# A change to a kernel

A Trainium2 kernel in Tile. Each change is traced through the code before it is run; then its result is given, and at the end why.

## The inputs

From the reference program:

~~~python
D_MODEL = 1024
BATCH = 1
SEQ = 256
DEPTH = 2
CHUNK = 64
Q_BLOCK = 128
NORM_EPS = 1e-6
POOL_WIDTH = D_MODEL // 4
POOL_GROUPS = 4
POOL_GROUP_DIM = POOL_WIDTH // POOL_GROUPS
POOL_WINDOWS = (2, 4, 8, 16)
CONV_WIDTH = D_MODEL // 4
CONV_K = 3
SGU_WIDTH = D_MODEL // 4
SGU_GROUPS = 4
SGU_GROUP_DIM = SGU_WIDTH // SGU_GROUPS
SGU_SEG = 128
DIFF_HEADS = 4
DIFF_QK_DIM = 64
DIFF_V_DIM = 2 * DIFF_QK_DIM
ATTN_WIDTH = DIFF_HEADS * DIFF_V_DIM
REL_BUCKETS = 32
REL_MAX_DIST = 128
N_SOFTMAX_MAPS = 2 * DIFF_HEADS
N_BRANCH = 4
D_FF = 2816
N_EXPERTS = 8
TOP_K = 2
D_FF_EXPERT = 3584
N_DENSE = (DEPTH + 1) // 2
N_MOE = DEPTH // 2
OFF_POOL = 0
OFF_CONV = OFF_POOL + POOL_WIDTH
OFF_SGU = OFF_CONV + 3 * CONV_WIDTH
OFF_ATTN = OFF_SGU + 2 * SGU_WIDTH
OFF_GATE = OFF_ATTN + 3 * ATTN_WIDTH
IN_COLS = OFF_GATE + N_BRANCH * D_MODEL
kernel_name = "hybrid_pool_conv_sgu_diffattn_moe"
~~~

The reference program's inputs, by name, type and shape:

~~~text
x: float32 [1, 256, 1024]
rel_bias: float32 [32, 8]
norm1_g: float32 [2, 1024]
w_in: float32 [2, 1024, 7168]
pool_w: float32 [2, 4, 64, 64]
pool_scale: float32 [2, 256]
conv_w: float32 [2, 3, 256]
sgu_ln_g: float32 [2, 256]
sgu_w: float32 [2, 4, 128, 128]
sgu_b: float32 [2, 4, 128]
q_norm_g: float32 [2, 64]
k_norm_g: float32 [2, 64]
diff_lambda: float32 [2, 4, 64]
subln_g: float32 [2, 128]
w_branch_pool: float32 [2, 256, 1024]
w_branch_conv: float32 [2, 256, 1024]
w_branch_sgu: float32 [2, 256, 1024]
w_branch_attn: float32 [2, 512, 1024]
w_out: float32 [2, 1024, 1024]
norm2_g: float32 [2, 1024]
ffn_w_gate_up: float32 [1, 1024, 5632]
ffn_w_down: float32 [1, 2816, 1024]
router_w: float32 [1, 1024, 8]
moe_w_gate_up: float32 [1, 8, 1024, 7168]
moe_w_down: float32 [1, 8, 3584, 1024]
~~~

## The kernel

This version passes the check below. Parts that the changes do not touch are left out, as marked.

~~~python
import math
from contextlib import ExitStack
import numpy as np
import concourse.bass as bass
import concourse.tile as tile
from concourse import mybir
from concourse._compat import with_exitstack
F32 = mybir.dt.float32
F32R = mybir.dt.float32r
I32 = mybir.dt.int32
U32 = mybir.dt.uint32
AF = mybir.ActivationFunctionType
OP = mybir.AluOpType
AX = mybir.AxisListType
S = 256
D = 1024
# ... lines 17 to 22 left out
NE = 8
EPS = 1e-6
NEG = -1e30
# ... lines 26 to 29 left out
def trunk(ctx: ExitStack, tc: tile.TileContext, x, rel_bias, norm1_g, w_in, pool_w, pool_scale,
# ... lines 31 to 35 left out
    mm = nc.tensor.matmul
    V = nc.vector
    A = nc.scalar
    const = ctx.enter_context(tc.tile_pool(name="const", bufs=1))
    rawp = ctx.enter_context(tc.tile_pool(name="raw", bufs=RAW_BUFS))
    hlp = ctx.enter_context(tc.tile_pool(name="hl", bufs=HL_BUFS))
    psm = ctx.enter_context(tc.tile_pool(name="psm", bufs=4, space=bass.MemoryType.PSUM))
    dram = ctx.enter_context(tc.tile_pool(name="scratch", bufs=1, space=bass.MemoryType.DRAM))
# ... lines 44 to 51 left out
    for l in range(2):
        def gates(b):
            return [cols(w_in[l], OFF_GATE + b * D + 256 * i) for i in range(4)]
        def projection(w):
            return [rows(w[l], 256 * i) for i in range(w.shape[1] // 256)]
# ... lines 57 to 85 left out
    raw = {}
    def prep(u):
# ... lines 88 to 91 left out
            raw[i] = rawp.tile([128, a, c], F32, tag="raw", name="raw")
# ... lines 93 to 101 left out
        A.copy(h, t)
        V.tensor_sub(lo, t, h.bitcast(F32))
        ready[u] = (h, lo)
    def nxt():
# ... lines 106 to 110 left out
        return ready.pop(u)
    def mm3(o, lh, ll, rh, rl, start, stop):
        mm(o, lh, rh, start=start, stop=False, skip_group_check=True)
        mm(o, lh, rl, start=False, stop=False, skip_group_check=True)
        mm(o, ll, rh, start=False, stop=stop, skip_group_check=True)
    loaded = {"set": None}
    TANH_SETS = ("exp_and_others", "gelu_and_others", "silu_and_others")
    def act_set(*names):
        if loaded["set"] not in names:
            A.preload_act_table_set(names[0])
# ... lines 121 to 123 left out
    def bank(tag="mm"):
        return (psm if tag == "mm" else psa["p"]).tile([128, 512], F32, tag=tag, name=tag)
    vrow = const.tile([128, 128], F32, name="vrow")
    nc.gpsimd.memset(vrow, 0.0)
    A.dma_start(vrow[0:16], norm1_g.rearrange("l (k p) -> (l k) p", p=128))
    A.dma_start(vrow[16:32], norm2_g.rearrange("l (k p) -> (l k) p", p=128))
    A.dma_start(vrow[32:36], pool_scale.rearrange("l (k p) -> (l k) p", p=128))
    A.dma_start(vrow[36:48], conv_w.rearrange("l j (k p) -> (l j k) p", p=128))
    A.dma_start(vrow[48:50], subln_g)
    for h in range(2):
        A.dma_start(vrow[50:52, h * 64:h * 64 + 64], q_norm_g)
        A.dma_start(vrow[52:54, h * 64:h * 64 + 64], k_norm_g)
    jp = const.tile([128, 128], F32, name="jp")
    nc.gpsimd.iota(jp, pattern=[[1, 128]], base=0, channel_multiplier=-1,
                   allow_small_or_imprecise_dtypes=True)
    ident = const.tile([128, 128], F32, name="ident")
    V.tensor_scalar(ident, jp, 0.0, None, op0=OP.is_equal)
    ones = const.tile([128, 128], F32, name="ones")
    V.memset(ones, 1.0)
    epsc = const.tile([128, 1], F32, name="epsc")
    V.memset(epsc, EPS)
    hT = const.tile([128, KT, S], F32, name="hT")
    cv = const.tile([128, 128], F32, name="cv")
    g2c = cv[:, 24:32]
    dense = ExitStack()
    dw = dense.enter_context(tc.tile_pool(name="dense", bufs=1))
    psa["p"] = dense.enter_context(tc.tile_pool(name="psa", bufs=4, space=bass.MemoryType.PSUM))
    xt = dw.tile([128, 2, D], F32, tag="merged", name="xt")
    x2 = x[0].rearrange("(i p) d -> p i d", p=128)
    for i in range(2):
        nc.sync.dma_start(xt[:, i], x2[:, i])
    for i in range(2):
        for half in range(2):
            ps = bank()
            for j in range(4):
                nc.tensor.transpose(ps[:, j * 128:j * 128 + 128],
                                    xt[:, i, (half * 4 + j) * 128:(half * 4 + j + 1) * 128], ident)
            V.tensor_copy(hT[:, half * 4:half * 4 + 4, i * 128:i * 128 + 128],
                          ps.rearrange("p (k t) -> p k t", k=4))
# ... lines 163 to 178 stand in the diff
        return ps.rearrange("p (n t) -> p n t", n=2)
    def newton(r, r0, v, t):
# ... lines 181 to 196 stand in the diff
    def norm_in(b, g):
        for k in (2 * b, 2 * b + 1):
            A.activation(xh[:, k], hT[:, k], AF.Copy, scale=g[:, k:k + 1])
            V.scalar_tensor_tensor(xl[:, k], hT[:, k], g[:, k:k + 1], xh[:, k].bitcast(F32),
                                   op0=OP.mult, op1=OP.subtract)
    def norm_sq():
        for b in range(4):
            sqs[b] = work(b)
            A.activation(sqs[b], hT[:, 2 * b:2 * b + 2], AF.Square)
# ... lines 206 to 221 stand in the diff
            for kk in range(4):
                k = half * 4 + kk
                for n in range(2):
                    c = slice(n * 128, n * 128 + 128)
                    mm3(ps[:, n * S:n * S + S], h[:, kk, c], lo[:, kk, c], xh[:, k], xl[:, k],
                        k == 0 and n == 0, k == KT - 1)
    def tm_block(ps):
        for half in range(2):
            h, lo = nxt()
            for kk in range(4):
# ... lines 232 to 236 left out
    def row_block(accs, yh, yl, k0, first, last, hook=None):
        def part(b, k, w):
            for n in range(2):
                c = slice((2 * b + n) * 128, (2 * b + n + 1) * 128)
                mm3(accs[b][:, n * S:n * S + S], w[0][:, 0, c], w[1][:, 0, c], yh[:, k0 + k], yl[:, k0 + k],
                    first and n == 0 and k == 0, last and k == 1)
        w = [nxt(), nxt()]
        for b in range(4):
            for k in range(2):
                part(b, k, w[k])
            if hook:
                hook(b)
    for b in range(4):
        norm_in(b, cv[:, 0:8])
    norm_sq()
    bias = dw.tile([128, 8, 256], F32, name="bias")
    def make_bias():
        oneh = dw.tile([32, 384], F32, tag="at", name="oneh")
# ... lines 255 to 262 stand in the diff
        ps = bank()
        mm(ps[0:8, :384], rbt, oneh, start=True, stop=True)
        vb = dw.tile([8, 384], F32, tag="e", name="vb")
        V.tensor_copy(vb, ps[0:8, :384])
        sc = dram.tile([8, 384], F32, name="relb")
        nc.gpsimd.dma_start(sc, vb)
        tmp = dw.tile([128, 8, 256], F32, tag="merged", name="brev")
        for m in range(8):
# ... lines 271 to 282 stand in the diff
        g1 = cv[:, l * 8:l * 8 + 8]
        psc = cv[:, 32 + 2 * l:34 + 2 * l]
        cw = cv[:, 36 + 6 * l:42 + 6 * l]
        small = {}
        def loads():
            pw = dw.tile([128, 2, 128], F32, name="pw")
            nc.gpsimd.memset(pw, 0.0)
            for t in range(2):
                for s in range(2):
                    nc.gpsimd.dma_start(pw[s * 64:s * 64 + 64, t, s * 64:s * 64 + 64], pool_w[l, 2 * t + s])
            sw = dw.tile([128, 4, 128], F32, name="sw")
            nc.gpsimd.dma_start(sw, sgu_w[l].rearrange("g p q -> p g q"))
            lg = dw.tile([128, 256], F32, name="lg")
            nc.gpsimd.dma_start(lg, bass.AP(tensor=sgu_ln_g.tensor, offset=sgu_ln_g.offset + l * 256,
                                            ap=[[0, 128], [1, 256]]))
            sb = dw.tile([128, 2, 128], F32, name="sb")
            for t in range(2):
                for s in range(2):
                    nc.gpsimd.dma_start(sb[s * 64:s * 64 + 64, t],
                                        bass.AP(tensor=sgu_b.tensor,
                                                offset=sgu_b.offset + (l * 4 + 2 * t + s) * 128,
                                                ap=[[0, 64], [1, 128]]))
            dl = dw.tile([128, 4, 64], F32, name="dl")
            nc.gpsimd.dma_start(dl, bass.AP(tensor=diff_lambda.tensor, offset=diff_lambda.offset + l * 256,
                                            ap=[[0, 128], [64, 4], [1, 64]]))
            small.update(pw=pw, sw=sw, lg=lg, sb=sb, dl=dl)
        def prepare():
            dl = small["dl"]
            pr = dw.tile([128, 2, 64], F32, name="dlp")
            sm = dw.tile([128, 2], F32, name="dls")
            lam = dw.tile([128, 1], F32, name="lam")
            V.tensor_mul(pr, dl[:, 0:4:2], dl[:, 1:4:2])
            V.tensor_reduce(sm, pr, axis=AX.X, op=OP.add)
            act_set(LN_EXP, "exp_and_others")
            A.activation(sm, sm, AF.Exp)
            V.scalar_tensor_tensor(lam, sm[:, 0:1], lam_init, sm[:, 1:2], op0=OP.add, op1=OP.subtract)
            qg = dw.tile([128, 1], F32, name="qg")
            V.tensor_scalar(qg, cv[:, 50 + l:51 + l], 0.125, None, op0=OP.mult)
            sg = dw.tile([128, 1], F32, name="sg")
            V.tensor_scalar(sg, cv[:, 48 + l:49 + l], 1.0 - lam_init, None, op0=OP.mult)
            small.update(lam=lam, qg=qg, sg=sg)
        def sgu_weights():
            ps = bank()
            for g in range(4):
                nc.tensor.transpose(ps[:, g * 128:g * 128 + 128], small["sw"][:, g], ident)
            wt = dw.tile([128, 4, 128], F32, name="wt")
            V.tensor_copy(wt, ps.rearrange("p (g q) -> p g q", g=4))
            nc.gpsimd.affine_select(wt, wt, pattern=[[0, 4], [1, 128]], compare_op=OP.is_ge, fill=0.0,
                                    base=0, channel_multiplier=-1)
            small["wt"] = wt
        q = dw.tile([128, 8, S], F32, name="q")
        va = dw.tile([128, 2, 512], F32, name="va")
# ... lines 335 to 361 stand in the diff
        att = {}
        halves = ((0, 256), (256, 384))
        def att_s(h, m):
            def f():
                if m == 0:
                    att[h] = (dw.tile([128, 2, 384], F32, tag="e", name="e"),
                              dw.tile([128, 2, 2], F32, tag="mx", name="mx", bufs=2),
                              dw.tile([128, 2, 2], F32, tag="sm", name="sm", bufs=2))
                e, mx, sm = att[h]
                ps = bank()
                r = slice(m * 64, m * 64 + 64)
                mm(ps[:, 0:256], q[r, h, 128:256], q[r, 4 + h, :], start=True, stop=True)
                mm(ps[:, 256:384], q[r, h, 0:128], q[r, 4 + h, 0:128], start=True, stop=True)
                V.tensor_add(e[:, m, 0:256], ps[:, 0:256], bias[:, 2 * h + m])
                V.tensor_add(e[:, m, 256:384], ps[:, 256:384], bias[:, 2 * h + m, 128:256])
                act_set("exp_and_others")
                for i, (a, z) in enumerate(halves):
                    V.tensor_reduce(mx[:, m, i:i + 1], e[:, m, a:z], axis=AX.X, op=OP.max, negate=True)
                    A.activation(e[:, m, a:z], e[:, m, a:z], AF.Exp, bias=mx[:, m, i:i + 1],
                                 accum_out=sm[:, m, i:i + 1])
            return f
        def att_d(h):
            def f():
                e, mx, sm = att[h]
                V.reciprocal(sm, sm)
                V.tensor_scalar(sm[:, 1], sm[:, 1], small["lam"], None, op0=OP.mult)
                for i, (a, z) in enumerate(halves):
                    V.tensor_scalar(e[:, 1, a:z], e[:, 1, a:z], sm[:, 1, i:i + 1], None, op0=OP.mult)
                for i, (a, z) in enumerate(halves):
                    V.scalar_tensor_tensor(e[:, 0, a:z], e[:, 0, a:z], sm[:, 0, i:i + 1], e[:, 1, a:z],
                                           op0=OP.mult, op1=OP.subtract)
                att[h] = e
            return f
        def att_t(h):
            def f():
                e = att[h]
                ps = bank()
                for j, c in enumerate((256, 0, 128)):
                    nc.tensor.transpose(ps[:, j * 128:j * 128 + 128], e[:, 0, c:c + 128], ident)
                at = dw.tile([128, 384], F32, tag="at", name="at")
                A.copy(at, ps[:, :384])
                att[h] = at
# ... lines 404 to 430 stand in the diff
        def split(key, src):
            ys[key] = (dw.tile([128, 2, S], F32R, tag="ysh", name="ysh"),
                       dw.tile([128, 2, S], F32R, tag="ysl", name="ysl"))
            A.copy(ys[key][0], src)
            V.tensor_sub(ys[key][1], src, ys[key][0].bitcast(F32))
        def pool_evac(ps):
            for i, n in enumerate(("pa", "p2", "p4")):
                w[n] = work(i, 16)
                nc.gpsimd.memset(w[n][:, :, 0:16], 0.0)
            V.tensor_mul(w["pa"][:, :, 16:], v2(ps), bc2(rb))
        def pool_sums():
# ... lines 442 to 444 left out
            pd = w["pd"] = work(3)
            def take(part, t, src, win):
                V.tensor_mul(pd[part, t, 0:16], src[part, t, 16:32], count[part, t])
                V.scalar_tensor_tensor(pd[part, t, 16:], src[part, t, 32:], 1.0 / win, pa[part, t, 32:],
                                       op0=OP.mult, op1=OP.subtract)
            V.tensor_add(p2[:, :, 16:], pa[:, :, 16:], pa[:, :, 15:e - 1])
            take(lo, 0, p2, 2)
            V.tensor_add(p4[:, :, 16:], p2[:, :, 16:], p2[:, :, 14:e - 2])
            take(hi, 0, p4, 4)
            V.tensor_add(p2[:, 1, 16:], p4[:, 1, 16:], p4[:, 1, 12:e - 4])
            take(lo, 1, p2, 8)
            V.tensor_add(p4[:, 1, 16:], p2[:, 1, 16:], p2[:, 1, 8:e - 8])
            take(hi, 1, p4, 16)
            V.tensor_sub(pd[:, :, 0:16], pd[:, :, 0:16], pa[:, :, 16:32])
        def pool_mix():
            ps = bank()
# ... lines 461 to 476 stand in the diff
        def conv_mix():
            cc, cz = w["cc"], w["cz"]
            for t in range(2):
                V.tensor_scalar(cc[:, t], cz[:, t, 0:S], cw[:, t:t + 1], None, op0=OP.mult)
                V.scalar_tensor_tensor(cc[:, t], cz[:, t, 1:S + 1], cw[:, 2 + t:3 + t], cc[:, t],
                                       op0=OP.mult, op1=OP.add)
                V.scalar_tensor_tensor(cc[:, t], cz[:, t, 2:S + 2], cw[:, 4 + t:5 + t], cc[:, t],
                                       op0=OP.mult, op1=OP.add)
            V.tensor_mul(cc, cc, w["cb"])
        vs = dw.tile([128, 4, 2], F32, name="vs")
        def u_evac(ps):
            u = w["u"] = work(0)
            V.tensor_mul(u, v2(ps), bc2(rb))
            act_set("gelu_and_others")
            A.activation(u, u, AF.Gelu)
        def v_evac(ps):
# ... lines 493 to 499 stand in the diff
            V.tensor_scalar(vs[:, 0], vs[:, 0], 1.0 / 256, None, op0=OP.mult)
            s = work(2)
# ... lines 502 to 510 stand in the diff
            ps = bank()
            for t in range(2):
                for s in range(2):
                    g = 2 * t + s
                    for n in range(2):
                        mm(ps[s * 64:s * 64 + 64, t * S + n * 128:t * S + n * 128 + 128],
                           vn[:, n, g * 64:g * 64 + 64], small["wt"][:, g], start=True, stop=True)
            sv = work(3)
            for t in range(2):
                V.tensor_add(sv[:, t].rearrange("p (n q) -> p n q", n=2),
                             ps[:, t * S:t * S + S].rearrange("p (n q) -> p n q", n=2),
                             small["sb"][:, t:t + 1, :].to_broadcast([128, 2, 128]))
            V.tensor_mul(u, u, sv)
        acc = {}
        def project(yh, yl, n):
            acc["p"] = [bank("ac") for _ in range(4)]
            for j in range(n):
                row_block(acc["p"], yh, yl, 2 * j, j == 0, j == n - 1)
        def gate_evac(b, j):
# ... lines 530 to 546 stand in the diff
            V.tensor_sub(xl[:, 2 * j:2 * j + 2], m, xh[:, 2 * j:2 * j + 2].bitcast(F32))
# ... lines 548 to 593 stand in the diff
        for f in (pool_evac, conv_b, conv_c, conv_h):
            block(f)
        project(*ys["a"], 1)
        after()
        gates(0)
        block(u_evac)
        block(v_evac, tm_block)
        project(*ys["b"], 1)
        after()
        gates(1)
        project(*ys["c"], 1)
        after()
        gates(2)
        assert not side, side
        project(yd, ydl, 2)
        gates(3)
        for j in range(1, 4):
            merged_split(j)
        accs = [bank() for _ in range(4)]
        for j in range(4):
            row_block(accs, xh, xl, 2 * j, j == 0, j == 3, residual(accs, 0.5, done) if j == 3 else None)
    def residual(accs, scale, done):
        def f(b):
            V.scalar_tensor_tensor(hT[:, 2 * b:2 * b + 2], v2(accs[b]), scale, hT[:, 2 * b:2 * b + 2],
                                   op0=OP.mult, op1=OP.add)
            done(b)
# ... lines 620 to 624 left out
            if b == 3:
                norm_in(3, g)
                norm_sq()
        return done
    def ffn(done):
        n = D_FF // 256
        accs = [bank("ac") for _ in range(4)]
        act = {}
        for j in range(n + 1):
            if j < n:
# ... lines 635 to 648 stand in the diff
                al = dw.tile([128, 2, S], F32R, tag=("ysh", "ysl")[j % 2], name="al")
                A.copy(ah, tu)
                V.tensor_sub(al, tu, ah.bitcast(F32))
                act[j] = (ah, al)
            if j:
                row_block(accs, *act.pop(j - 1), 0, j == 1, j == n, residual(accs, 1.0, done) if j == n else None)
    token_mix(0, then_norm(cv[:, 16:24]))
    ffn(then_norm(cv[:, 8:16]))
    moe = ctx.enter_context(ExitStack())
    rwg = const.tile([128, KT, NE], F32, name="rwg")
    nc.gpsimd.dma_start(rwg, router_w[0].rearrange("(k p) e -> p k e", p=128))
    V.tensor_mul(rwg, rwg, g2c[:, :, None].to_broadcast([128, KT, NE]))
    iota8 = const.tile([128, NE], F32, name="iota8")
    nc.gpsimd.iota(iota8, pattern=[[1, NE]], base=0, channel_multiplier=0, allow_small_or_imprecise_dtypes=True)
    tri = const.tile([128, 128], F32, name="tri")
    V.tensor_scalar(tri, jp, 0.0, None, op0=OP.is_gt)
    slots = const.tile([128, 128], F32, name="slots")
    nc.gpsimd.iota(slots, pattern=[[1, 128]], base=0, channel_multiplier=0, allow_small_or_imprecise_dtypes=True)
    ssq = const.tile([128, 2, 2], F32, name="ssq")
    th = const.tile([128, 2, D], F32R, tag="xh", name="th")
    tl = const.tile([128, 2, D], F32R, tag="xl", name="tl")
    tok = {}
    def logits(b):
        if b == 0:
            tok["l"] = bank("ac")
        for k in (2 * b, 2 * b + 1):
            for i in range(2):
                mm(tok["l"][:, i * 8:i * 8 + 8], hT[:, k, i * 128:i * 128 + 128], rwg[:, k],
                   start=(i == 0 and k == 0), stop=(k == KT - 1), skip_group_check=True)
    def to_tokens(half):
        for i in range(2):
            ps = tok[half, i] = bank("ac" if i + 2 * half < 3 else "mm")
            for j in range(4):
                nc.tensor.transpose(ps[:, j * 128:j * 128 + 128],
                                    hT[:, half * 4 + j, i * 128:i * 128 + 128], ident)
    def tok_split(half, i):
        ps = tok.pop((half, i))
        c = slice(half * 512, half * 512 + 512)
        A.copy(th[:, i, c], ps)
        V.tensor_sub(tl[:, i, c], ps, th[:, i, c].bitcast(F32))
        s = dw.tile([128, 2, S], F32, tag=f"w{i}", name="tsq")
        A.activation(s.rearrange("p n t -> p (n t)"), ps, AF.Square, accum_out=ssq[:, half, i:i + 1])
# ... lines 691 to 701 left out
    lg = const.tile([128, 2, NE], F32, name="lg")
    V.tensor_copy(lg, tok["l"][:, 0:16].rearrange("p (i e) -> p i e", i=2))
    top = const.tile([128, 2, 8], F32, name="top")
    idx = const.tile([128, 2, 8], U32, name="idx")
    idf = const.tile([128, 2, 2], F32, name="idf")
    msk = const.tile([128, 2, 2, NE], F32, name="msk")
    M = const.tile([128, 2, NE], F32, name="M")
    for i in range(2):
        V.max(top[:, i], lg[:, i, 0:8])
        V.max_index(idx[:, i], top[:, i], lg[:, i, 0:8])
    V.tensor_copy(idf, idx[:, :, 0:2])
    for i in range(2):
        V.tensor_tensor(msk[:, i], iota8[:, None, :].to_broadcast([128, 2, NE]),
                        idf[:, i, :, None].to_broadcast([128, 2, NE]), op=OP.is_equal)
    V.tensor_add(M, msk[:, :, 0], msk[:, :, 1])
    pp = bank()
    tok_split(1, 0)
    mm(pp[:, 0:8], tri, M[:, 0], start=True, stop=False, skip_group_check=True)
    mm(pp[:, 8:16], ones, M[:, 0], start=False, stop=False, skip_group_check=True)
    mm(pp[:, 8:16], tri, M[:, 1], start=False, stop=True, skip_group_check=True)
    posm = const.tile([128, 2, NE], F32, name="posm")
    V.tensor_scalar(posm, M, -4096.0, 4096.0, op0=OP.mult, op1=OP.add)
# ... lines 724 to 726 left out
    md = moe.enter_context(tc.tile_pool(name="moe", bufs=1, reuse_waits="tile"))
    psy = moe.enter_context(tc.tile_pool(name="psy", bufs=2, space=bass.MemoryType.PSUM))
    sel = {}
    def one_hot(p, src):
        s = md.tile([128, 2, 256], F32R, tag="sel", name="sel", bufs=2)
# ... lines 732 to 737 left out
    def gather(p):
        s = sel[p]
        XH[p] = md.tile([128, KT, 256], F32R, tag="gxh", name="gxh", bufs=2)
        XL[p] = md.tile([128, KT, 256], F32R, tag="gxl", name="gxl", bufs=2)
        for kk in range(4):
            gather_part(p, kk)
    def gather_part(p, kk):
        s = sel[p]
        ps = bank()
        for n in range(2):
# ... lines 748 to 750 left out
            for i in range(2):
                mm(o, th[:, i, c], s[:, i], start=(n == 0 and i == 0), stop=False, skip_group_check=True)
                mm(o, tl[:, i, c], s[:, i], start=False, stop=(i == 1), skip_group_check=True)
        for n in range(2):
            k = 2 * kk + n
            o = ps[:, n * 256:n * 256 + 256]
            A.activation(XH[p][:, k], o, AF.Copy, scale=g2c[:, k:k + 1])
            V.scalar_tensor_tensor(XL[p][:, k], o, g2c[:, k:k + 1], XH[p][:, k].bitcast(F32),
                                   op0=OP.mult, op1=OP.subtract)
# ... lines 760 to 764 left out
    V.tensor_scalar(st[:, 0], st[:, 7], 1.0 / D, EPS, op0=OP.mult, op1=OP.add)
    act_set(LN_EXP)
    A.activation(st[:, 1], st[:, 0], AF.Ln)
    A.activation(st[:, 1], st[:, 1], AF.Exp, scale=-0.5)
    newton(st[:, 2], st[:, 1], st[:, 0], st[:, 3])
    V.tensor_sub(st[:, 4], top[:, :, 1], top[:, :, 0])
    V.tensor_mul(st[:, 4], st[:, 4], st[:, 2])
    A.activation(st[:, 4], st[:, 4], AF.Exp)
    V.tensor_scalar(st[:, 5], st[:, 4], 1.0, None, op0=OP.add)
    V.reciprocal(st[:, 5], st[:, 5])
    V.tensor_mul(st[:, 6], st[:, 4], st[:, 5])
    for i in range(2):
        V.tensor_copy(tab[:, i, :, 0], st[:, 2, i:i + 1].to_broadcast([128, NE]))
        V.tensor_scalar(tab[:, i, :, 1], msk[:, i, 0], st[:, 5, i:i + 1], None, op0=OP.mult)
        V.scalar_tensor_tensor(tab[:, i, :, 1], msk[:, i, 1], st[:, 6, i:i + 1], tab[:, i, :, 1],
                               op0=OP.mult, op1=OP.add)
    slot_rw = {}
    ST = {}
    def pair_meta(p):
        s = sel[p]
        sf = s.bitcast(F32)
        ps = psy.tile([128, 512], F32, tag="tr", name="tr")
        rw = md.tile([128, 2, 2], F32, tag="rw", name="rw", bufs=2)
        for a in range(2):
            for i in range(2):
                mm(ps[:, 2 * a:2 * a + 2], sf[:, i, a * 128:a * 128 + 128], tab[:, i, 2 * p + a],
                   start=(a == 0 and i == 0), stop=(i == 1), skip_group_check=True)
        V.tensor_copy(rw, ps[:, 0:4].rearrange("p (a c) -> p a c", a=2))
        ps = psy.tile([128, 512], F32, tag="tr", name="tr")
        for a in range(2):
            for i in range(2):
                nc.tensor.transpose(ps[:, a * 256 + i * 128:a * 256 + i * 128 + 128],
                                    sf[:, i, a * 128:a * 128 + 128], ident)
        t = md.tile([128, 2, 256], F32R, tag="selt", name="selt", bufs=2)
        A.copy(t, ps.rearrange("p (a t) -> p a t", a=2))
# ... lines 800 to 803 left out
    mm(pc[:, 0:8], ones, M[:, 0], start=True, stop=False)
    mm(pc[:, 0:8], ones, M[:, 1], start=False, stop=True)
# ... lines 806 to 809 left out
    h2 = md.tile([128, 2, D], F32, name="h2")
    acts = {}
    yacc = {}
    def up(e, meta=None):
# ... lines 814 to 816 left out
        for w in range(2):
            ps = bank()
# ... lines 819 to 824 left out
            if w == 0:
                if meta:
                    meta()
                tg = md.tile([128, 512], F32, tag="tg", name="tg", bufs=2)
                act_set("silu_and_others")
                A.activation(tg, ps, AF.Silu, scale=slot_rw[e][:, 0:1])
        ta = md.tile([128, 512], F32, tag="ta", name="ta", bufs=2)
        V.scalar_tensor_tensor(ta, res[1], slot_rw[e][:, 0:1], tg, op0=OP.mult, op1=OP.mult)
        return ta
    def flip_act(ta):
        ps = psy.tile([128, 512], F32, tag="tr", name="tr")
        for j in range(4):
            nc.tensor.transpose(ps[:, j * 128:j * 128 + 128], ta[:, j * 128:j * 128 + 128], ident)
        ah = md.tile([128, 4, 128], F32R, tag="ah", name="ah", bufs=2)
        al = md.tile([128, 4, 128], F32R, tag="al", name="al", bufs=2)
        A.copy(ah, ps.rearrange("p (j t) -> p j t", j=4))
        V.tensor_sub(al, ps.rearrange("p (j t) -> p j t", j=4), ah.bitcast(F32))
        return ah, al
    def down(e, j, ah, al):
        if j == 0:
            yacc[e] = [psy.tile([128, 512], F32, tag=f"y{n}", name="y", bufs=1) for n in range(2)]
# ... lines 846 to 852 left out
    def y_out(e):
        w = slot_rw[e][:, 1:2]
        yh = md.tile([128, D], F32R, tag="yh", name="yh")
        yl = md.tile([128, D], F32R, tag="yl", name="yl")
        for n in range(2):
            c = slice(n * 512, n * 512 + 512)
            A.activation(yh[:, c], yacc[e][n], AF.Copy, scale=w)
            V.scalar_tensor_tensor(yl[:, c], yacc[e][n], w, yh[:, c].bitcast(F32),
                                   op0=OP.mult, op1=OP.subtract)
        YS[e] = (yh, yl)
    def scatter(e, parts=(0, 1)):
        yh, yl = YS[e]
        for n in parts:
            for i in range(2):
                c = slice(n * 512, n * 512 + 512)
                ps = psy.tile([128, 512], F32, tag="tr", name="tr")
                mm(ps, ST[e][:, i * 128:i * 128 + 128], yh[:, c], start=True, stop=False)
                mm(ps, ST[e][:, i * 128:i * 128 + 128], yl[:, c], start=False, stop=True)
                V.tensor_add(h2[:, i, c], h2[:, i, c], ps)
    o2 = out[0].rearrange("(i p) d -> p i d", p=128)
    def experts(src):
        for i in range(NG + 1):
# ... lines 875 to 877 left out
            if i == 0 and src is posm:
                nc.gpsimd.tensor_add(h2, th.bitcast(F32), tl.bitcast(F32))
            if i:
                e1, j1 = divmod(i - 1, GE)
                down(e1, j1, *acts.pop(i - 1))
# ... lines 883 to 888 left out
            if e % 2 == 1 and e + 1 < NE and i < NG:
                p = e // 2 + 1
                if j == 2:
                    sel[p] = one_hot(p, src)
                    XH[p] = md.tile([128, KT, 256], F32R, tag="gxh", name="gxh", bufs=2)
                    XL[p] = md.tile([128, KT, 256], F32R, tag="gxl", name="gxl", bufs=2)
# ... lines 895 to 905 left out
    with tc.If(over > 128):
        expert_blocks()
        pos2 = md.tile([128, 2, NE], F32, name="pos2")
        V.tensor_scalar(pos2, posm, -128.0, None, op0=OP.add)
# ... lines 910 to 932 left out
def kernel(**inputs):
# ... lines 934 to 939 left out
    for name, a in given.items():
        a = np.ascontiguousarray(a)
        arrays[f"in_{name}_dram"] = a
        args.append(nc.dram_tensor(f"in_{name}_dram", a.shape, mybir.dt.from_np(a.dtype), kind="ExternalInput").ap())
    for i, (shape, dtype) in enumerate(_OUTS):
        args.append(nc.dram_tensor(f"out_{i}_dram", shape, mybir.dt.from_np(np.dtype(dtype)),
                                   kind="ExternalOutput").ap())
# ... lines 947 to 950 left out
~~~

## The check

Each version is built for the chip and then run in the instruction-level simulator with its race detector on. The run must end, and the outputs must be finite and agree with the reference within bounds. A version can fail by a data race, a semaphore race, a deadlock, NaN or inf, wrong values, a read of memory that it has not written, or a refusal by the build. The simulator fills memory that was never written with NaN and refuses most reads of bytes that still belong to an earlier tile. Tile gives a tile its slot at its first write; tiles of one tag take their slots in the order in which the code first writes them, while other ready work may be reordered; a deadlock over slots is found when the kernel is built.

## Change 1, to the kernel above

~~~diff
--- before.py
+++ after.py
@@ -163,16 +163,15 @@
     ps = bank()
     nc.tensor.transpose(ps[:, :128], vrow, ident)
     V.tensor_copy(cv, ps[:, :128])
-    bd64 = const.tile([128, 128], F32, name="bd64")
-    V.memset(bd64, 0.0)
-    V.memset(bd64[0:64, 0:64], 1.0)
-    V.memset(bd64[64:128, 64:128], 1.0)
+    pair = const.tile([128, 2], F32, name="pair")
+    V.memset(pair, 0.0)
+    V.memset(pair[0:64, 0:1], 1.0)
+    V.memset(pair[64:128, 1:2], 1.0)
     count = const.tile([128, 2, 16], F32, name="count")
     nc.gpsimd.dma_start(count, c_count)
     xh = const.tile([128, KT, S], F32R, tag="xh", name="xh")
     xl = const.tile([128, KT, S], F32R, tag="xl", name="xl")
     rb = dw.tile([128, S], F32, name="rb")
-    rtok = dw.tile([128, 2], F32, name="rtok")
     def bc2(t):
         return t[:, None, :].to_broadcast([128, 2, S])
     def v2(ps):
@@ -181,16 +180,24 @@
         V.scalar_tensor_tensor(t, v, -0.5, r0, op0=OP.mult, op1=OP.mult)
         V.tensor_mul(t, t, r0)
         V.scalar_tensor_tensor(r, t, 1.5, r0, op0=OP.add, op1=OP.mult)
-    def rstd(r, ss, n):
-        shape = list(r.shape)
-        v = dw.tile(shape, F32, tag="rv", name="rv")
-        y = dw.tile(shape, F32, tag="ry", name="ry")
-        t = dw.tile(shape, F32, tag="rt", name="rt")
-        V.tensor_scalar(v, ss, 1.0 / n, EPS, op0=OP.mult, op1=OP.add)
+    def rs_begin(name, ss, n, r2=None):
+        shape = list(ss.shape)
+        v = dw.tile(shape, F32, tag=f"rs_{name}_v", name=f"rs_{name}_v")
+        y = dw.tile(shape, F32, tag=f"rs_{name}_y", name=f"rs_{name}_y")
+        t = dw.tile(shape, F32, tag=f"rs_{name}_t", name=f"rs_{name}_t")
+        r = dw.tile(shape, F32, tag=f"rs_{name}_r", name=f"rs_{name}_r")
+        if r2 is None:
+            V.tensor_scalar(v, ss, 1.0 / n, EPS, op0=OP.mult, op1=OP.add)
+        else:
+            V.tensor_mul(v, ss, r2)
+            V.tensor_scalar(v, v, 1.0 / n, EPS, op0=OP.mult, op1=OP.add)
         act_set(LN_EXP)
         A.activation(y, v, AF.Ln)
         A.activation(y, y, AF.Exp, scale=-0.5)
-        newton(r, y, v, t)
+        return r, y, v, t
+    def rs_end(rs):
+        newton(*rs)
+        return rs[0]
     def work(i, pad=0):
         return dw.tile([128, 2, S + pad], F32, tag=f"w{i}", name=f"w{i}")
     sqs = {}
@@ -206,16 +213,19 @@
             if b % 2:
                 V.tensor_add(sqs[b], sqs[b], sqs[b - 1])
         V.tensor_add(sqs[3], sqs[3], sqs[1])
-    def norm_r():
-        ps = bank()
-        for n in range(2):
-            mm(ps[:, :S], ones, sqs[3][:, n], start=(n == 0), stop=(n == 1))
-        rstd(rb, ps[:, :S], D)
-    def norm_t():
+    nr = {}
+    def norm_a():
         ps = bank()
         for i in range(2):
-            mm(ps[:, i:i + 1], rb[0:1, i * 128:i * 128 + 128], ones[0:1, 0:1], start=True, stop=True)
-        V.tensor_copy(rtok, ps[:, :2])
+            for n in range(2):
+                mm(ps[:, i:i + 1], sqs[3][:, n, i * 128:i * 128 + 128], ones[:, 0:1], start=(n == 0), stop=(n == 1))
+        nr["rs"] = rs_begin("n", ps[:, 0:2], D)
+        nr["tok"] = rs_end(nr["rs"])
+    def norm_b():
+        ps = bank()
+        for i in range(2):
+            nc.tensor.transpose(ps[:, i * 128:i * 128 + 128], nr["tok"][:, i:i + 1].to_broadcast([128, 128]), ident)
+        V.tensor_copy(rb, ps[:, 0:S])
     def cm_block(ps):
         for half in range(2):
             h, lo = nxt()
@@ -255,8 +265,8 @@
         nc.gpsimd.dma_start(oneh, c_bucket)
         rbt = dw.tile([32, 8], F32, name="rbt")
         nc.gpsimd.dma_start(rbt, rel_bias)
-        flip = dw.tile([128, 128], F32, tag="o", name="flip")
-        jq = dw.tile([128, 128], F32, tag="osq", name="jq")
+        flip = dw.tile([128, 128], F32, tag="osq1", name="flip")
+        jq = dw.tile([128, 128], F32, tag="osq0", name="jq")
         nc.gpsimd.iota(jq, pattern=[[1, 128]], base=-127, channel_multiplier=1,
                        allow_small_or_imprecise_dtypes=True)
         V.tensor_scalar(flip, jq, 0.0, None, op0=OP.is_equal)
@@ -271,12 +281,14 @@
             src = bass.AP(tensor=sc.tensor, offset=sc.offset + m * 384, ap=[[1, 128], [1, 256]])
             nc.gpsimd.dma_start(tmp[:, m], src)
         return flip, tmp
-    def place_bias(flip, tmp):
-        for p in range(4):
+    def place_bias(p):
+        def f():
+            flip, tmp = flip_tmp
             ps = bank()
             mm(ps, flip, tmp[:, 2 * p:2 * p + 2].rearrange("p m k -> p (m k)"), start=True, stop=True)
-            V.tensor_copy(bias[:, 2 * p:2 * p + 2], ps.rearrange("p (m k) -> p m k", m=2))
-        V.memset(bias[0:64, :, 192:256], NEG)
+            A.copy(bias[:, 2 * p:2 * p + 2], ps.rearrange("p (m k) -> p m k", m=2))
+            nc.gpsimd.memset(bias[0:64, 2 * p:2 * p + 2, 192:256], NEG)
+        return f
     flip_tmp = make_bias()
     def token_mix(l, done):
         lam_init = 0.8 - 0.6 * math.exp(-0.3 * l)
@@ -335,27 +347,49 @@
         qsq = {}
         def qk_evac(b):
             def f(ps):
-                V.tensor_mul(q[:, 2 * b:2 * b + 2], v2(ps), bc2(rb))
-                s = work(b)
-                A.activation(s, q[:, 2 * b:2 * b + 2], AF.Square)
-                qsq[b] = s
-            return f
-        def qk_norm(b):
+                A.copy(q[:, 2 * b:2 * b + 2], v2(ps))
+                qsq[b] = work(b)
+                A.activation(qsq[b], v2(ps), AF.Square)
+            return f
+        def qk_ss(w):
             def f():
                 ps = bank()
-                for n in range(2):
-                    mm(ps[:, n * S:n * S + S], bd64, qsq[b][:, n], start=True, stop=True)
-                r = dw.tile([128, 512], F32, tag="rr", name="qr")
-                rstd(r, ps, 64)
-                g = small["qg"] if b < 2 else cv[:, 52 + l:53 + l]
-                V.scalar_tensor_tensor(q[:, 2 * b:2 * b + 2], q[:, 2 * b:2 * b + 2], g, v2(r),
-                                       op0=OP.mult, op1=OP.mult)
+                for t in range(4):
+                    for i in range(2):
+                        mm(ps[:, i * 8 + 2 * t:i * 8 + 2 * t + 2],
+                           qsq[2 * w + t // 2][:, t % 2, i * 128:i * 128 + 128], pair, start=True, stop=True)
+                r2 = dw.tile([128, 2], F32, name="r2")
+                V.tensor_mul(r2, nr["tok"], nr["tok"])
+                qsq["rs", w] = rs_begin("q", ps[:, 0:16].rearrange("p (i g) -> p i g", i=2), 64,
+                                        r2[:, :, None].to_broadcast([128, 2, 8]))
+            return f
+        def qk_r(w):
+            def f():
+                r = rs_end(qsq["rs", w])
+                V.tensor_mul(r, r, nr["tok"][:, :, None].to_broadcast([128, 2, 8]))
+                x = qsq["r", w] = dw.tile([128, 2, 8, 64], F32, tag="ot", name="rx")
+                for i in range(2):
+                    A.copy(x[:, i], r[:, i, :, None].to_broadcast([128, 8, 64]))
+            return f
+        def qk_norm(w):
+            def f():
+                g = small["qg"] if w == 0 else cv[:, 52 + l:53 + l]
+                r = qsq["r", w]
+                for b in (2 * w, 2 * w + 1):
+                    ps = bank()
+                    for n in range(2):
+                        t = 2 * (b - 2 * w) + n
+                        for i in range(2):
+                            nc.tensor.transpose(ps[:, n * S + i * 128:n * S + i * 128 + 128],
+                                                r[:, i, 2 * t:2 * t + 2].rearrange("p g c -> p (g c)"), ident)
+                    V.scalar_tensor_tensor(q[:, 2 * b:2 * b + 2], q[:, 2 * b:2 * b + 2], g, v2(ps),
+                                           op0=OP.mult, op1=OP.mult)
             return f
         def va_evac(b):
             def f(ps):
                 for i in range(2):
                     A.activation(va[:, i, b * 256:b * 256 + 256], ps[:, i * S:i * S + S], AF.Copy,
-                                 scale=rtok[:, i:i + 1])
+                                 scale=nr["tok"][:, i:i + 1])
             return f
         yd = dw.tile([128, 4, S], F32R, name="yd")
         ydl = dw.tile([128, 4, S], F32R, name="ydl")
@@ -404,27 +438,45 @@
             return f
         def att_o(h):
             def f():
+                if h == 0:
+                    att["o"] = dw.tile([128, 4, S], F32, tag="ot", name="ot")
+                ot = att["o"]
                 at = att[h]
                 ps = bank()
                 c = slice(h * 128, h * 128 + 128)
                 mm(ps[:, 0:256], va[:, 0, c], at[:, 0:256], start=True, stop=False, skip_group_check=True)
                 mm(ps[:, 128:256], va[:, 1, c], at[:, 256:384], start=False, stop=True, skip_group_check=True)
-                o = dw.tile([128, S], F32, tag="o", name="o")
-                s = dw.tile([128, S], F32, tag="osq", name="osq")
-                A.copy(o, ps[:, :S])
+                s = dw.tile([128, S], F32, tag=f"osq{h % 2}", name="osq")
+                A.copy(ot[:, h], ps[:, :S])
                 A.activation(s, ps[:, :S], AF.Square)
-                att[h] = (o, s)
-            return f
-        def att_n(h):
+                att[h] = s
+            return f
+        def att_ss(p):
             def f():
-                o, s = att.pop(h)
                 ps = bank()
-                mm(ps[:, :S], ones, s, start=True, stop=True)
-                r = dw.tile([128, S], F32, tag="rr", name="or")
-                rstd(r, ps[:, :S], 128)
-                V.scalar_tensor_tensor(o, o, small["sg"], r, op0=OP.mult, op1=OP.mult)
-                A.copy(yd[:, h], o)
-                V.tensor_sub(ydl[:, h], o, yd[:, h].bitcast(F32))
+                for a in range(2):
+                    for i in range(2):
+                        mm(ps[:, 2 * a + i:2 * a + i + 1], att[2 * p + a][:, i * 128:i * 128 + 128], ones[:, 0:1],
+                           start=True, stop=True)
+                att["rs"] = rs_begin("o", ps[:, 0:4], 128)
+            return f
+        def att_r():
+            att["r"] = rs_end(att["rs"])
+        def att_n(p):
+            def f():
+                ps = bank()
+                for a in range(2):
+                    for i in range(2):
+                        nc.tensor.transpose(ps[:, a * S + i * 128:a * S + i * 128 + 128],
+                                            att["r"][:, 2 * a + i:2 * a + i + 1].to_broadcast([128, 128]), ident)
+                o = att["o"][:, 2 * p:2 * p + 2]
+                V.scalar_tensor_tensor(o, o, small["sg"], v2(ps), op0=OP.mult, op1=OP.mult)
+            return f
+        def att_split(p):
+            def f():
+                o, h = att["o"][:, 2 * p:2 * p + 2], yd[:, 2 * p:2 * p + 2]
+                A.copy(h, o)
+                V.tensor_sub(ydl[:, 2 * p:2 * p + 2], o, h.bitcast(F32))
             return f
         w = {}
         ys = {}
@@ -461,16 +513,15 @@
             for t in range(2):
                 mm(ps[:, t * S:t * S + S], small["pw"][:, t], w["pd"][:, t], start=True, stop=True)
             for t in range(2):
-                V.tensor_scalar(w["pd"][:, t], ps[:, t * S:t * S + S], psc[:, t:t + 1], None, op0=OP.mult)
-            split("a", w["pd"])
+                A.activation(w["pd"][:, t], ps[:, t * S:t * S + S], AF.Copy, scale=psc[:, t:t + 1])
         def conv_b(ps):
-            w["cb"] = work(0)
+            w["cb"] = work(4)
             V.tensor_mul(w["cb"], v2(ps), bc2(rb))
         def conv_c(ps):
-            w["cc"] = work(1)
+            w["cc"] = work(5)
             V.tensor_mul(w["cc"], v2(ps), bc2(rb))
         def conv_h(ps):
-            cz = w["cz"] = work(2, 16)
+            cz = w["cz"] = work(6, 16)
             nc.gpsimd.memset(cz[:, :, 0:2], 0.0)
             V.tensor_mul(cz[:, :, 2:2 + S], v2(ps), bc2(rb))
             V.tensor_mul(cz[:, :, 2:2 + S], cz[:, :, 2:2 + S], w["cc"])
@@ -493,7 +544,7 @@
             vn = w["vn"] = work(1)
             act_set("gelu_and_others")
             for i in range(2):
-                A.activation(vn[:, i], ps[:, i * S:i * S + S], AF.Gelu, scale=rtok[:, i:i + 1],
+                A.activation(vn[:, i], ps[:, i * S:i * S + S], AF.Gelu, scale=nr["tok"][:, i:i + 1],
                              accum_out=vs[:, 0, i:i + 1])
         def v_norm():
             vn = w["vn"]
@@ -502,9 +553,12 @@
             for i in range(2):
                 V.tensor_scalar(vn[:, i], vn[:, i], vs[:, 0, i:i + 1], None, op0=OP.subtract)
                 A.activation(s[:, i], vn[:, i], AF.Square, accum_out=vs[:, 1, i:i + 1])
-            rstd(vs[:, 2], vs[:, 1], 256)
+        def v_rs():
+            w["rs"] = rs_begin("v", vs[:, 1], 256)
+        def v_scale():
+            vn, r = w["vn"], rs_end(w["rs"])
             for i in range(2):
-                V.scalar_tensor_tensor(vn[:, i], vn[:, i], vs[:, 2, i:i + 1], small["lg"],
+                V.scalar_tensor_tensor(vn[:, i], vn[:, i], r[:, i:i + 1], small["lg"],
                                        op0=OP.mult, op1=OP.mult)
         def sgu_mix():
             vn, u = w["vn"], w["u"]
@@ -530,17 +584,19 @@
             def f(ps):
                 if b == 0 and j == 0:
                     acc["m"] = dw.tile([128, KT, S], F32, tag="merged", name="merged")
-                g = dw.tile([128, 2, S], F32, tag="gate", name="gate", bufs=2)
-                m = acc["m"][:, 2 * j:2 * j + 2]
+                g = acc["g"] = dw.tile([128, 2, S], F32, tag="gate", name="gate", bufs=2)
                 V.tensor_mul(g, v2(ps), bc2(rb))
                 act_set(*TANH_SETS)
                 A.activation(g, g, AF.Tanh, scale=0.5)
-                if b == 0:
-                    V.scalar_tensor_tensor(m, g, 1.0, v2(acc["p"][j]), op0=OP.add, op1=OP.mult)
-                else:
-                    V.scalar_tensor_tensor(g, g, 1.0, v2(acc["p"][j]), op0=OP.add, op1=OP.mult)
-                    V.tensor_add(m, m, g)
-            return f
+            return f
+        def gate_merge(b, j):
+            g = acc["g"]
+            m = acc["m"][:, 2 * j:2 * j + 2]
+            if b == 0:
+                V.scalar_tensor_tensor(m, g, 1.0, v2(acc["p"][j]), op0=OP.add, op1=OP.mult)
+            else:
+                V.scalar_tensor_tensor(g, g, 1.0, v2(acc["p"][j]), op0=OP.add, op1=OP.mult)
+                V.tensor_add(m, m, g)
         def merged_split(j):
             m = acc["m"][:, 2 * j:2 * j + 2]
             A.copy(xh[:, 2 * j:2 * j + 2], m)
@@ -548,46 +604,58 @@
         side = {}
         def at(i, *fs):
             side.setdefault(i, []).extend(fs)
-        for b in range(4):
-            at(b + 2, qk_norm(b))
+        at(2, qk_ss(0))
+        at(3, qk_r(0))
+        at(4, qk_norm(0), qk_ss(1))
+        at(5, qk_r(1), sgu_weights)
+        at(6, qk_norm(1), pool_sums)
+        at(8, pool_mix)
+        at(9, lambda: split("a", w["pd"]))
+        at(10, conv_mix)
+        at(11, lambda: split("b", w["cc"]))
+        at(16, v_norm)
+        at(17, v_rs)
+        at(18, v_scale)
+        at(19, sgu_mix)
+        at(20, lambda: split("c", w["u"]))
         if l == 0:
-            at(6, lambda: place_bias(*flip_tmp))
-        at(5, sgu_weights)
-        at(6, pool_sums)
-        at(8, pool_mix)
-        at(10, conv_mix)
-        at(12, lambda: split("b", w["cc"]))
-        at(16, v_norm)
-        at(18, sgu_mix)
-        at(19, lambda: split("c", w["u"]))
-        for h in range(4):
-            at(7 + 4 * h, att_s(h, 0))
-            at(8 + 4 * h, att_s(h, 1))
-            at(9 + 4 * h, att_d(h))
-            at(10 + 4 * h, att_t(h))
-            at(11 + 4 * h, att_o(h))
-            at(12 + 4 * h, att_n(h))
+            for p in range(4):
+                at((3, 4, 5, 7)[p], place_bias(p))
+        for h, i in enumerate((7, 11, 15, 18)):
+            at(i, att_s(h, 0))
+            at(i + 1, att_s(h, 1))
+            at(i + 2, att_d(h))
+            at(i + 3, att_t(h))
+            at(i + 4, att_o(h))
+        for p, i in enumerate((17, 23)):
+            at(i, att_ss(p))
+            at(i + 1, att_r)
+            at(i + 2, att_n(p))
+            at(i + 3, att_split(p))
+        for i in side:
+            side[i].sort(key=lambda f: 0 if "att_t" in f.__qualname__ else 1)
         n = 0
         def after():
             nonlocal n
             for f in side.pop(n, []):
                 f()
             n += 1
-        def block(f, kind=cm_block, first=()):
+        def block(f, kind=cm_block, first=(), last=()):
             ps = bank()
             kind(ps)
             for s in first:
                 s()
             f(ps)
             after()
+            for s in last:
+                s()
         def gates(b):
             for j in range(4):
-                block(gate_evac(b, j), first=[lambda: merged_split(0)] if b == 3 and j == 3 else ())
-        block(qk_evac(0), first=(norm_r,))
-        norm_t()
-        loads()
-        prepare()
-        for b in range(1, 4):
+                block(gate_evac(b, j), first=[lambda: merged_split(0)] if b == 3 and j == 3 else (),
+                      last=[lambda: gate_merge(b, j)])
+        block(qk_evac(0), last=(norm_a, loads, prepare))
+        block(qk_evac(1), last=(norm_b,))
+        for b in range(2, 4):
             block(qk_evac(b))
         for b in range(2):
             block(va_evac(b), tm_block)
@@ -635,14 +703,19 @@
                 pg = bank()
                 cm_block(pg)
                 if j == 0:
-                    norm_r()
+                    norm_a()
                 tg = work(j % 2)
                 tu = work(2 + j % 2)
-                V.tensor_mul(tg, v2(pg), bc2(rb))
                 act_set("silu_and_others")
-                A.activation(tg, tg, AF.Silu)
+                if j:
+                    V.tensor_mul(tg, v2(pg), bc2(rb))
+                    A.activation(tg, tg, AF.Silu)
                 pu = bank()
                 cm_block(pu)
+                if j == 0:
+                    norm_b()
+                    V.tensor_mul(tg, v2(pg), bc2(rb))
+                    A.activation(tg, tg, AF.Silu)
                 V.tensor_mul(tu, v2(pu), bc2(rb))
                 V.tensor_mul(tu, tu, tg)
                 ah = dw.tile([128, 2, S], F32R, tag="gate", name="ah", bufs=2)
~~~

### Trace

1. Hunks in order.
- `bd64` becomes `pair` [128,2]; `rtok` is dropped.
- `rstd` becomes `rs_begin`/`rs_end`, tags `rs_{n,q,v,o}_{v,y,t,r}` in `dw`.
- `norm_r`/`norm_t` become `norm_a` (statistics per token, `nr["tok"]`) and `norm_b` (transposes into `rb`).
- `flip`, `jq` move to tags `osq1`, `osq0`; `place_bias` becomes four closures, with ScalarE copies and GpSimd memsets.
- `qk_evac` stores raw q and its squares; `qk_ss`, `qk_r`, `qk_norm` follow; `rx` has tag `ot`.
- `att_o` fills `ot` [128,4,S]; `att_ss`, `att_r`, `att_n`, `att_split` follow.
- `split("a")` moves out of `pool_mix`; conv uses `w4`–`w6`.
- `v_norm` is split; `gate_merge` leaves `gate_evac`; the side schedule is rewritten; `ffn` defers Silu at j = 0.

2. Does every side entry run before `assert not side`? `after()` counts q blocks 0–3, va 4–5, pool/conv 6–9, project a 10, gates(0) 11–14, u 15, v 16, project b 17, gates(1) 18–21, project c 22, gates(2) 23–26. The last entry is `att_split(1)` at 23+3 = 26. The assertion holds, and `project(yd, ydl, 2)` comes after it.

3. `norm_a`. `mm(ps[:, i:i+1], sqs[3][:, n, i*128:...], ones[:, 0:1], start=(n==0), stop=(n==1))` gives [128 tokens, 1], a sum over partitions and n. The second i's start clears bits over the bank, but column 0's group is already finished and the Trainium skill's PSUM page says that data is not cleared. `rs_begin` reads exactly the two written columns. `newton(*rs)` receives (r, y, v, t), the order of its signature.

4. Is `sqs[3]` still alive, now that `norm_a` runs after `qk_evac(0)`? It sits in `w3`. `qk_evac(0)` first-writes `work(0)` only, and `sqs[0]` was last read in `norm_sq`. `w3` is rewritten by `qk_evac(3)`, later in the code. In `ffn`, `norm_a()` precedes `work(0)` and `work(2)`; `work(3)` comes at j = 1.

5. `norm_b`: `transpose(ps[:, i*128:...], nr["tok"][:, i:i+1].to_broadcast([128,128]), ident)` gives tok[token] in all 128 rows, so `rb` matches its old layout. The operand is a free-dimension repeat with partitions from dim 0. The first reader of `rb` is `pool_evac` at block 6, after block 1's `last=(norm_b,)`. `va_evac` and `v_evac` read `nr["tok"]` [128,2] in place of `rtok`, same indexing.

6. q and k. For w=0, t=0, i=0: squares [128 channels,128 tokens] times `pair` yields two 64-channel sums in columns 0:2. For t=3, i=1: columns 14:16. All 16 columns are filled before the rearrange "(i g)", g = 2t + half. Each is a complete one-matmul group, so the clears cost nothing. With raw q, ss·tok²/64+eps is the variance of the scaled q, and `V.tensor_mul(r, r, nr["tok"]...)` restores the factor. The result is q_raw·tok·r·g, the old product. In `rs_begin` the multiply has one PSUM input and one SBUF broadcast, which is legal.

7. `rx` [128,2,8,64]: transposing `r[:, i, 2*t:2*t+2]` flattened to 128 columns puts group 2t on rows 0–63 and 2t+1 on 64–127, tokens along the free axis. With n as tile within b, the two i fill all 512 columns that `v2(ps)` reads. `small["qg"]` comes from `prepare` in block 0; its first use is at 4.

8. Tag `ot`, one buffer: `rx` w=0 is written at 3 and read at 4; w=1 is written at 5 and read at 6; `att["o"]` is first written at 11. Both shapes are 4096 bytes per partition. No later tile's first write stands ahead of an earlier tile's last reader.

9. Attention, starts 7, 11, 15, 18. `e` is one slot: `att_s(1,0)` at 11 follows `att_t(0)` at 10; `att_s(2,0)` at 15 follows `att_t(1)` at 14. Head 3 starts at 18, where `att_t(2)` also stands. Would `att_s(3,0)` be issued first and wait for a reader behind it? Heads are appended in order, and the sort on `"att_t" in f.__qualname__` also puts `att_t` first; "att_s" and "att_split" do not match it. `at`: `att_t(3)` at 21 follows `att_o(2)` at 19.

10. `osq0`: `jq`, then h=0 at 11, read by `att_ss(0)` at 17, then h=2 at 19. `osq1`: `flip` is last read by `place_bias(3)` at 7; h=1 writes at 15, is read at 17, and h=3 writes at 22. `att_ss(1)` at 23 has both inputs. `att_n(0)` needs `att_r` at 18 and runs at 19.

11. Bias: head 0 needs rows 0,1, placed at 3 with their mask; head 3 needs rows 6,7, placed at 7 and read from 18. GpSimd masks SBUF only. `brev` in `merged` is last read at 7; `acc["m"]` is first written by the merge at 11.

12. Work slots: `pd` (`w3`) is written at 6 and split at 9, before project a. Conv's `w4`–`w6` let pool finish; `conv_mix` at 10, split b at 11, after project a's readers of `ysh`. u takes `w0` at 15; v takes `w1`, `w2`; `sv` takes `w3` at 19. v: 16, 17, 18, 19, then split c at 20, before project c. `v_scale` reads `r` [128,2], matching `vs[:, 1]`.

13. Gates: `acc["g"]` is set in `f(ps)` and read by `gate_merge` of the same block; no side function rewrites it. `merged_split(0)` at b=3, j=3 follows that block's matmuls and j=0's merge; j=3 is merged before the later splits.

14. `ffn` j=0: banks pg, norm_a, pu, norm_b are four, the count of `mm`. norm_a's frees before pu needs anything; pg frees after `norm_b` and the multiply, both already in line. `act_set("silu_and_others")` follows `norm_a`'s Ln/Exp, and `norm_b` uses no table, so Silu finds its set.

15. Space: removed `rr`, `rv`, `ry`, `rt` 8192, `o` and `osq` 2048, `bd64` 512 bytes. Added `ot` 4096, `osq0/1` 2048, `w4`–`w6` 6272, and small `rs_*` tiles under 1 KiB. Growth is about 2 KiB; the total cannot be formed because `RAW_BUFS` and `HL_BUFS` are left out. No printed line still names `rstd`, `rtok` or `bd64`.

16. No fault was found. The riskiest new access is the shared one-slot `ot`, closed by `qk_norm(1)` at 6 preceding `att_o(0)` at 11; next come `e` at step 18, closed by the sort, and the unseen space margin. A pass is the expected result.

Verdict before the run: it passes the check (chance of passing: 82 in 100).

### Result

The version passed the check.

## Why change 1 passed

A near version deadlocked:

~~~text
DeadlockException: Deadlock detected!
Tile sb_5198 (needed by I-5199, InstDMACopy from kernel.py::313) is waiting for a slot of tag 'sb' (without tag= or offset=, a tile's tag is its name) of pool 'dense' (bufs=1); all of that tag's slots are held by sb_303.
Tile ot_1651 (needed by I-1742, InstTensorScalarPtr from kernel.py::180) is waiting for a slot of tag 'ot' (without tag= or offset=, a tile's tag is its name) of pool 'dense' (bufs=1); all of that tag's slots are held by ot_1177.
[cut]
~~~

From that version to this one:

~~~diff
--- before.py
+++ after.py
@@ -183,8 +183,8 @@
     def rs_begin(name, ss, n, r2=None):
         shape = list(ss.shape)
-        v = dw.tile(shape, F32, tag=name + "v", name=name + "v")
-        y = dw.tile(shape, F32, tag=name + "y", name=name + "y")
-        t = dw.tile(shape, F32, tag=name + "t", name=name + "t")
-        r = dw.tile(shape, F32, tag=name + "r", name=name + "r")
+        v = dw.tile(shape, F32, tag=f"rs_{name}_v", name=f"rs_{name}_v")
+        y = dw.tile(shape, F32, tag=f"rs_{name}_y", name=f"rs_{name}_y")
+        t = dw.tile(shape, F32, tag=f"rs_{name}_t", name=f"rs_{name}_t")
+        r = dw.tile(shape, F32, tag=f"rs_{name}_r", name=f"rs_{name}_r")
         if r2 is None:
             V.tensor_scalar(v, ss, 1.0 / n, EPS, op0=OP.mult, op1=OP.add)
~~~

`rs_begin` now takes its tiles under `tag=f"rs_{name}_t"`. The call `rs_begin("o", ps[:, 0:4], 128)` therefore gets `rs_o_t`, apart from the tag `"ot"` that `rx` and `att["o"]` share with one buffer in `dw`.

In the near version `name + "t"` with name `"o"` spelled `"ot"`. The `att["o"]` tile is first written at side step 11 by `att_o(0)` and last read at 26 by `att_split(1)`. Between them, at 18, `att_r` runs `newton`, whose first line `V.scalar_tensor_tensor(t, v, -0.5, r0, ...)` makes the first write of its `t`. That write needs the slot that `att["o"]` keeps until readers that need `newton`'s own result.

The message fits: `ot_1651`, needed by I-1742, an `InstTensorScalarPtr`, waits while `ot_1177` holds the only slot; likely these are `newton`'s `t` and `att["o"]`. The wait of `sb_5198` on `sb_303` is likely a consequence: `sgu_mix` at 19 reads the first `sb` after the blocked work.

The deciding rule is in the message: a tile's tag decides its slots, and here all slots of `'ot'` are held. The code supplies the colliding strings. Tile found this while building, so that version gives no program for a chip.

The trace in hindsight. The forecast was right. Step 8 came nearest: it chose tag `ot` as the place to test and ordered `rx` before `att["o"]` correctly. Step 1 listed `rs_{n,q,v,o}_{v,y,t,r}`, but no step compared those spellings with the other tags of `dw`, which is what the near version broke.

Step 16 says of `e` at 18 "closed by the sort"; the append order already closes it, since `att_t(2)` is added to 18 before `att_s(3, 0)`, as step 9 had noted.

The recount of the side steps (last 26), the 4096-byte `ot` tiles and the growth of about 2 KiB agrees. The pass settles the space doubt left open in step 15, where `RAW_BUFS` and `HL_BUFS` were unseen.

To carry over. When a helper builds pool tags from a name argument, spell out every resulting tag and compare it with the fixed tags of the same pool. For any match, check whether the single slot's holder is still to be read by work that needs the newcomer.
